# A change to a kernel

A Trainium2 kernel in raw Bass. Each change is traced through the code before it is run; then its result is given, and at the end why.

## The inputs

From the reference program:

~~~python
D_MODEL = 1024
BATCH = 1
SEQ = 512
DEPTH = 1
CHUNK = 64
SSD_HEADS = 16
SSD_HEAD_DIM = 64
SSD_INNER = SSD_HEADS * SSD_HEAD_DIM
SSD_GROUPS = 2
SSD_STATE = 128
SSD_CONV = 4
SSD_SCAN_CHUNK = CHUNK
CONV_DIM = SSD_INNER + 2 * SSD_GROUPS * SSD_STATE
SB_HEADS = 16
SB_HEAD_DIM = 64
SB_INNER = SB_HEADS * SB_HEAD_DIM
SB_BLOCK = 128
N_BRANCH = 2
IN_SIZES = (SSD_INNER, CONV_DIM, SSD_HEADS, SB_INNER, SB_INNER, SB_INNER, SB_INNER, N_BRANCH * D_MODEL)
IN_COLS = sum(IN_SIZES)
EPS = 1e-6
NSA_HEADS = 8
NSA_KV_GROUPS = 2
NSA_HEAD_DIM = 64
CMP_LEN = 32
CMP_STRIDE = 16
CMP_HIDDEN = 128
SLC_LEN = 64
N_SELECT = 16
WINDOW = 512
Q_BLOCK = 128
FORCE_SCORE = 1e4
HGRN_HEADS = 4
HGRN_KEY_DIM = 128
HGRN_VAL_DIM = 128
HGRN_CHUNK = 64
D_FF = -(-8 * D_MODEL // (3 * 256)) * 256
RMS_EPS = 1e-6
NSA_WIDTH = NSA_HEADS * NSA_HEAD_DIM
NSA_KV_WIDTH = NSA_KV_GROUPS * NSA_HEAD_DIM
HGRN_KEY_WIDTH = HGRN_HEADS * HGRN_KEY_DIM
HGRN_VAL_WIDTH = HGRN_HEADS * HGRN_VAL_DIM
def setup_inputs(seed=0):
    out = dict(first_inputs(seed))
    for name, value in second_inputs(seed + 1).items():
        if name != "x":
            out[name + "_2"] = value
    return out
def setup_inputs(seed=0):
    import zlib
    import numpy as np
    out = dict(_drawn_inputs(seed))
    spreads = {}
    factors = {'b_gate': 8.0,
     'd_skip': 2.67,
     'norm_mix_2': 6.008,
     'q_norm_2': 8.0,
     'k_norm_2': 8.0,
     'cmp_pos_k_2': 3.506,
     'hgrn_lb_logits_2': 3.363,
     'hgrn_o_norm_2': 8.0,
     'norm_ffn_2': 16.727,
     'cmp_pos_v_2': 6.54}
    for name, (base, spread) in spreads.items():
        noise = np.random.default_rng([zlib.crc32(name.encode()), seed]).standard_normal(out[name].shape)
        drawn = base * np.exp(spread * noise) if base else spread * noise
        out[name] = jnp.asarray(drawn.astype(out[name].dtype))
    for name, factor in factors.items():
        out[name] = (out[name] * factor).astype(out[name].dtype)
    return out
~~~

## The kernel

This version passes the check below. Parts that the changes do not touch are left out, as marked.

~~~python
from contextlib import ExitStack
import numpy as np
import concourse.bass as bass
from concourse import mybir
ALU = mybir.AluOpType
ACT = mybir.ActivationFunctionType
AX = mybir.AxisListType
F32 = mybir.dt.float32
F32R = mybir.dt.float32r
BF16 = mybir.dt.bfloat16
U8 = mybir.dt.uint8
P = 128
T = 512
D = 1024
NT = T // P
NK = D // P
EPS = 1e-6
NEG = -1e30
HD = 64
# ... lines 20 to 24 left out
SH = 16
# ... lines 26 to 49 left out
def plan():
    blocks, tiles, steps = [], [], []
    def tile(kind, i):
        tiles.append((kind, i))
        return len(tiles) - 1
# ... lines 55 to 61 left out
    def token(w, col, kind, half, src, k0=0, kn=NK):
# ... lines 63 to 108 left out
    for half in range(2):
# ... lines 110 to 126 left out
    rows_ = normed(["out1", "mix"])
# ... lines 128 to 149 left out
    for a, e in FFP:
        for c in range(a, e):
            steps += feature("w_gate_up", [(P * c, P), (DFF + P * c, P)], [("ff_gate", (c, c - a)), ("ff_up", (c, c - a))], "AA")
        for half in range(2):
            steps += token("w_down", 512 * half, "down", (a, half), "B", k0=a, kn=e - a)
# ... lines 155 to 158 left out
def opened(b, s):
    return [b["tiles"][j] for j, k in sliced(b, s) if k == 0 and b["kb"] == 0]
# ... lines 161 to 164 left out
READER = {"dt_t": "S", "gates_t": "S", "xbc": "S", "dt": "V", "z": "V", "k": "S", "q": "S", "v": "S", "gate": "S", "y_ssd": "V",
          "z_sb": "V", "gate2": "S", "y_sb": "V", "out1": "S", "kv": "S", "qn": "S", "kcv": "S", "gates": "S",
          "turn_qk": "S", "hi": "S", "hg": "V", "hq": "V", "hf": "V", "level": "V", "hout": "S", "out2": "V",
          "ff_gate": "V", "ff_up": "V", "down": "V"}
class Ring:
    def __init__(self, size):
        self.size, self.ends, self.count, self.at = size, [], {"V": 0, "S": 0}, {}
    def use(self, key, reader):
        self.count[reader] += 1
        self.at[key] = len(self.ends)
# ... lines 175 to 180 left out
def plan_tiles():
# ... lines 182 to 199 left out
    count = {"V": 0, "S": 0}
# ... lines 201 to 204 left out
    bank, before = {}, {}
    groups = {"turn": (4, 6, 7), "dt": (7,), "level": (2, 3), "hout": (2, 3), "turn_qk": (2, 3), "hq": (0, 1), "hf": (0, 1)}
    uses, last = {}, {}
# ... lines 208 to 210 left out
        bank[g] = banks[i % len(banks)]
        before[g] = last.get(bank[g])
        last[bank[g]] = g
# ... lines 214 to 217 left out
def plan_aux():
    ring = Ring(2)
    for s in STEPS:
        if s[0] == "xturn":
            ring.use(s, "S")
        if s[0] == "ssd_decay":
            ring.use("decay", "V")
        if s[0] == "ssd":
            _, c, part = s
            if part == 0:
                ring.use(("scores", c), "V")
            if part < 4:
                ring.use(("decay", c, part), "S")
            if part == 4:
                for g in range(2):
                    if c > 0:
                        ring.use(("y_off", c, g), "V")
                for g in range(2):
                    if c < NT - 1:
                        ring.use(("state", c, g), "V")
# ... lines 238 to 250 left out
def plan_splits():
    order, need, last = [], {}, {}
# ... lines 253 to 257 left out
    for s in STEPS:
# ... lines 259 to 266 left out
        if s[0] == "gemm":
            b = BLOCKS[s[1]]
            for j, k in sliced(b, s[2]):
                ts = [j] if b["form"] == "token" else range(NT)
                need[s[1], j, k] = max(last[b["srcs"][j], t, b["kb"] + k] for t in ts)
# ... lines 272 to 277 left out
PRODUCTS = [s for s in SPLITS if s[0] in ("tile", "merge")]
class Columns:
    def __init__(self, spans):
        self.spans, self.width = {}, 0
        for name, n in spans:
            self.spans[name] = slice(self.width, self.width + n)
            self.width += n
    def at(self, name):
        return self.spans[name]
# ... lines 287 to 293 stand in the diff
STAT = 700
BANK_LOGITS, BANK_WT, BANK_O = 4, 6, 7
LATE = min(n for n, b in enumerate(BLOCKS) if TILES[b["tiles"][0]][0] == "z_sb") + 1
LAST_DOWN = len(TILES) - 8
MERGE_AFTER = max(n for n, b in enumerate(BLOCKS) if b["w"] == "gate_sb")
TURNS = [s for s in SPLITS if s[0] in ("turn", "nsa")]
def block_of(kind):
    return min(n for n, b in enumerate(BLOCKS) if TILES[b["tiles"][0]][0] == kind)
def end_of(kind, i=None):
# ... lines 303 to 305 left out
def emit(nc, dram, spill, out):
    ctx = ExitStack()
    with ctx:
        def sb(name, shape, dt=F32):
            return ctx.enter_context(nc.sbuf_tensor(name, shape, dt))
        def sem(name):
            return ctx.enter_context(nc.semaphore(name))
        wraw = [sb(f"wraw{i}", [P, PIECE]) for i in range(2)]
        whi = [sb(f"whi{i}", [P, BLK], F32R) for i in range(2)]
        wlo = [sb(f"wlo{i}", [P, BLK], F32R) for i in range(2)]
        swraw = sb("swraw", [P, NK * 24])
        swhi = sb("swhi", [P, NK * 24], F32R)
        swlo = sb("swlo", [P, NK * 24], F32R)
        a_hi, a_lo = sb("a_hi", [P, NK, T], F32R), sb("a_lo", [P, NK, T], F32R)
        b_hi, b_lo = sb("b_hi", [P, NK, T], F32R), sb("b_lo", [P, NK, T], F32R)
        ACTS = {"A": (a_hi, a_lo), "B": (b_hi, b_lo)}
        cst = sb("cst", [P, CST.width])
# ... lines 323 to 328 stand in the diff
            n = int(np.prod(shape))
            v = arena[:, int(kb * 256):int(kb * 256) + n]
            assert kb * 256 + n <= ARENA, (kb, shape)
            if len(shape) == 2:
                v = v.rearrange("p (a b) -> p a b", b=shape[1])
            if len(shape) == 3:
                v = v.rearrange("p (a b c) -> p a b c", b=shape[1], c=shape[2])
            return v
        used = [0]
# ... lines 338 to 341 left out
        bank = [ctx.enter_context(nc.psum_tensor(f"bank{i}", [P, 512], F32)) for i in range(8)]
# ... lines 343 to 345 left out
        w2 = cst[:, P:P + 2 * HD].rearrange("p (a b) -> p a b", b=HD)
        pos = cst[:, P + 2 * HD:P + 2 * HD + CL].rearrange("p (a b) -> p a b", b=CL // 2)
        heads4 = cst[:, P + 2 * HD + CL:P + 2 * HD + CL + 4]
        one = cst[:, P + 2 * HD + CL + 4:P + 2 * HD + CL + 68]
        identb = cstb[:, CSTB.at("ident")]
        strict = cstb[:, CSTB.at("strict")]
        after = cstb[:, CSTB.at("after")]
        def V(name, i=0, n=1):
            a = VEC.at(name).start
            return vec[:, a + i:a + i + n]
        xt = mem(72, [NT, D])
        xs = mem(16, [NT, D])
        bct = mem(32, [4, T])
# ... lines 359 to 365 left out
        kf = mem(72, [NK, T])
        qf = mem(0, [NK, T])
        vt = mem(32, [NT, D])
        junks = {"x": mem(0, [NT, D]), "y": mem(52, [NT, D])}
        rows = {"x": mem(64, [D]), "y": mem(48, [D]), "mix": mem(80, [D]), "ffn": mem(0, [D])}
        craw = mem(0, [2, T])
        cacc = mem(48, [2, T])
        csig = mem(52, [2, T])
        cx = mem(56, [2, T])
        sgt = mem(68, [2, T])
        adt_hi, adt_lo = b_hi[:, 4, 0:64], b_lo[:, 4, 0:64]
        ones_r = b_hi[:, 5, 0:P]
        sb_sig = mem(48, [2, T])
        sb_fail = mem(52, [2 * 516])
        sb_w = mem(57, [3, T])
        sb_wT = mem(63, [2, T])
        zeros = mem(67.5, [1])
        small_t = {"dt": mem(12, [T]), "gates": mem(10, [T])}
        tt = mem(48, [2, T])
        mg = mem(16, [NK, T])
# ... lines 386 to 393 left out
        kcf = mem(48, [2, T])
        kc2 = mem(24, [2, 2, T])
        w1 = [mem(56, [CL // 2, P]), mem(72, [CL // 2, P])]
        qn_ = mem(32, [NT, 4, P])
        qT = mem(40, [4, T])
        kT = mem(64, [2, T])
# ... lines 400 to 402 left out
        vcd = mem(14, [2, 4, HD])
# ... lines 404 to 409 left out
        np_ = [mem(kb, [2, T]) for kb in (24, 28, 60)]
        npT = mem(56, [2, T])
# ... lines 412 to 414 left out
        hset = [[mem(kb, [T]) for kb in kbs] for kbs in ((72, 74, 76, 78), (4, 6, 8, 78))]
        hqk = [[mem(kb, [T]) for kb in kbs] for kbs in ((80, 86), (84, 82))]
# ... lines 417 to 443 left out
        s_w = [sem(f"s_w{i}") for i in range(2)]
        s_sw = sem("s_small_weights")
        s_cst, s_ident = sem("s_constants"), sem("s_identity")
        s_tri, s_hg = sem("s_decays_spread"), sem("s_hgrn_gated")
        s_x = [sem(f"s_x{t}") for t in range(NT)]
        s_row = {name: sem("s_row_" + name) for name in ROWS}
        s_yz, s_spill, s_back = sem("s_gated"), sem("s_residual_stored"), sem("s_residual_back")
        s_kc2, s_pos, s_posr = sem("s_kc_spread"), sem("s_positions_hidden"), sem("s_positions_read")
        s_hi, s_lo = sem("s_weights_hi"), sem("s_weights_lo")
        s_shi, s_slo = sem("s_small_hi"), sem("s_small_lo")
        s_blk, s_tile = sem("s_block_used"), sem("s_tile_summed")
        s_end = {"V": sem("s_tile_read_v"), "S": sem("s_tile_read_s")}
        s_split = sem("s_chunk_split")
        s_round = sem("s_chunk_rounded")
        s_sg = sem("s_sigmoid")
        s_conv, s_csig, s_cx = sem("s_conv"), sem("s_conv_sigmoid"), sem("s_conv_silu")
        s_aux = sem("s_aux_summed")
        s_auxend = {"V": sem("s_aux_read_v"), "S": sem("s_aux_read_s")}
        s_ss, s_rec, s_rt, s_norm = sem("s_squares"), sem("s_mean"), sem("s_root"), sem("s_normed")
        s_dt, s_dte, s_ex = sem("s_dt"), sem("s_dt_exp"), sem("s_decays")
        s_xd = sem("s_x_dt")
# ... lines 465 to 470 stand in the diff
        s_out = sem("s_stored")
        s_hid4, s_hidz = sem("s_hidden_repeated"), sem("s_hidden_zero")
        s_late, s_hc = sem("s_late_constants"), sem("s_hgrn_constants")
        s_hid, s_gelu, s_kc, s_kct, s_kcr, s_vcd = (sem("s_hidden"), sem("s_gelu"), sem("s_kc"), sem("s_kc_turned"),
                                                    sem("s_kc_read"), sem("s_vc_ready"))
        s_cqk, s_cs, s_ce, s_cp, s_ctr, s_cpt = (
            sem("s_cmp_logits"), sem("s_cmp_shifted"), sem("s_cmp_exp"), sem("s_cmp_weights"), sem("s_cmp_turned"),
            sem("s_cmp_wT"))
        s_nqk, s_nmx, s_np, s_nw, s_ntr, s_npt, s_npv, s_nm = (
            sem("s_nsa_logits"), sem("s_nsa_max"), sem("s_nsa_exp"), sem("s_nsa_weights"), sem("s_nsa_turned"),
            sem("s_nsa_wT"), sem("s_nsa_summed"), sem("s_nsa_out"))
        s_nf = sem("s_nsa_factors")
        s_hlb, s_hlev = sem("s_lower"), sem("s_hgrn_operands")
# ... lines 484 to 491 left out
        def piece(n, i):
            return slice(PIECE * i, min(PIECE * i + PIECE, width(n)))
# ... lines 494 to 502 left out
        def sigmoid_ready(g):
            if READER[TILES[g][0]] == "S":
                return ended(g)
            return s_sg, sum(READER[TILES[x][0]] == "V" for x in SIG_TILES[:SIG_TILES.index(g) + 1])
        def end_sem(kind):
            who, n = end_of(kind)
            return s_end[who], n
# ... lines 510 to 518 left out
        def _(sp):
            by_token = lambda ap: ap.rearrange("(a p) d -> p a d", p=P)
            for t in range(NT):
                if t == 2:
                    sp.dma_start(cst[:, :], dram["cst"]).then_inc(s_ident, 16)
                    sp.dma_start(rows["x"], dram["norm_pre"]).then_inc(s_row["x"], 16)
                sp.dma_start(xt[:, t, :], by_token(dram["x"])[:, t, :]).then_inc(s_x[t], 16)
            sp.dma_start(swraw[:, 0:NK * SH], dram["w_dt"]).then_inc(s_sw, 16)
            for n in range(NB):
# ... lines 528 to 535 left out
                if n == block_of("z") + 3:
                    sp.wait_ge(s_yd, 4 * NT)
                    sp.wait_ge(s_xd, 2 * NT)
                    sp.dma_start(rows["y"], dram["ssd_norm"]).then_inc(s_row["y"], 16)
                if n == LATE:
                    sp.wait_ge(s_pv, SH * NT)
                    sp.dma_start(xres, by_token(dram["x"])).then_inc(s_res, 16)
                    sp.dma_start(npost, dram["norm_post"]).then_inc(s_res, 16)
                if n == LATE + 2:
                    sp.dma_start(rows["mix"], dram["norm_mix"]).then_inc(s_row["mix"], 16)
# ... lines 546 to 559 left out
                if n == block_of("out2"):
# ... lines 561 to 564 left out
                    sp.dma_start(rows["ffn"], dram["norm_ffn"]).then_inc(s_row["ffn"], 16)
            for half in range(2):
                for t in range(NT):
                    sp.wait_ge(*ended(LAST_DOWN + 4 * half + t))
                    cols = slice(512 * half, 512 * half + 512)
# ... lines 570 to 572 left out
        def _(pe):
            def mm(o, lhsT, rhs, start, stop, **kw):
                return nc.tensor.matmul(o, lhsT, rhs, start=start, stop=stop, **kw)
# ... lines 576 to 588 left out
            def gemm(n, s):
# ... lines 590 to 596 left out
                for j, k in sliced(b, s):
# ... lines 598 to 603 left out
                    kk = b["kb"] + k
                    if b["form"] == "feature":
                        w = slice(256 * k + P * j, 256 * k + P * j + P)
                        pairs = [(whi[slot][:, w], xh[:, k, :]), (whi[slot][:, w], xl[:, k, :]),
                                 (wlo[slot][:, w], xh[:, k, :])]
                    else:
                        w, ts = slice(512 * k, 512 * k + 512), slice(P * j, P * j + P)
                        pairs = [(xh[:, kk, ts], whi[slot][:, w]), (xh[:, kk, ts], wlo[slot][:, w]),
                                 (xl[:, kk, ts], whi[slot][:, w])]
                    for i, (l, r) in enumerate(pairs):
                        last = mm(ps[:, :], l, r, kk == 0 and i == 0, kk == b["total"] - 1 and i == 2)
# ... lines 615 to 618 left out
            def turn(name, t, half, g):
                src = {"x": xt, "y": xs, "mix": xn, "hgrn": mixt, "ffn": xn}[name]
                if (name, t, half) == ("x", 0, 0):
# ... lines 622 to 624 left out
                c0 = 512 * half if name != "hgrn" else 0
# ... lines 626 to 638 left out
            def small_turn(kind, g, cols):
                pe.wait_ge(*end_sem(kind + "_t"))
# ... lines 641 to 683 left out
            def cmp(qt, i):
                if i == 0:
# ... lines 686 to 691 left out
                    for h in range(NH):
                        g, r = divmod(h, 4)
                        rows_ = slice(HD * g, HD * g + HD)
# ... lines 695 to 705 left out
            def nsa(u):
                def turned(v, b):
# ... lines 708 to 715 left out
                    for b_ in both:
                        for kb in range(kend // P):
                            o = kend * b_ + P * kb if kend <= 256 else P * kb
                            last = nc.tensor.transpose(bank[BANK_WT][:, o:o + P], np_[v % 3][:, b_, P * kb:P * kb + P], ident)
                    last.then_inc(s_ntr, len(both))
                def summed(v, b):
                    qt, h = divmod(v, NH)
                    out_ = bank[BANK_O]
                    if h == 0 and b == 0:
# ... lines 725 to 729 left out
                        mm(out_[:, :], identb, zerob[:, 0:1].to_broadcast([P, 512]), True, False, skip_group_check=True)
                        for c in range(4):
                            mm(out_[:, P * c:P * c + P], vcd[:, c // 2, 2 * (c % 2):2 * (c % 2) + 2, :].rearrange("p a b -> p (a b)"),
                               cpT[:, qt, c // 2, :], False, False, skip_group_check=True)
                    pe.wait_ge(s_npt, 2 * v + b + 1)
                    o = out_[HD * (h % 2):HD * (h % 2) + HD, P * (h // 2):P * (h // 2) + P]
                    for kb in range(qt + 1):
                        end = kb == qt and b == 1 and h == NH - 1
                        last = mm(o, vst[:, kb, P * b + HD * (h // 4):P * b + HD * (h // 4) + HD],
                                  npT[:, b, P * kb:P * kb + P], False, end, skip_group_check=True)
                    last.then_inc(s_npv, 1)
                v, w = u - NSA_LAG, u - NSA_LAG - 1
                if u < UNITS:
                    qt, h = divmod(u, NH)
                    g, r = divmod(h, 4)
                    rows_, kend = slice(HD * g, HD * g + HD), P * (qt + 1)
# ... lines 746 to 751 left out
                    if kend <= 256:
                        ps = bank[BANK_LOGITS + u % 2][:, 0:2 * kend].rearrange("p (a b) -> p a b", b=kend)
                        mm(ps, qT[rows_, r, P * qt:P * qt + P], kT[rows_, :, 0:kend], True, False)
                        mm(ps[:, :, kend - P:kend], identb, after.unsqueeze(1).to_broadcast([P, 2, P]), False, True)                            .then_inc(s_nqk, 2)
                    else:
                        for b in range(2):
                            ps = nsa_logits(u, b)
                            mm(ps, qT[rows_, r, P * qt:P * qt + P], kT[rows_, b, 0:kend], True, False)
                            mm(ps[:, kend - P:kend], identb, after, False, True).then_inc(s_nqk, 1)
# ... lines 761 to 768 left out
            def level(h, n, g):
# ... lines 770 to 773 left out
                if n == 0:
                    last = mm(ps[:, :], one[:, 0:1].to_broadcast([P, P]), k_, True, True)
                elif n == 1:
                    last = mm(ps[:, 1:T:2], one[:, 0:1].to_broadcast([P, P]), k_[:, 1:T:2], True, True)
                elif w < P:
                    up = lambda ap: ap.rearrange("p (a b c) -> p a b c", b=2, c=w)[:, :, 1, :]
                    rows_ = HD if w == HD else P
                    for t in range(NT):
                        ts = slice(P * t, P * t + P)
                        last = mm(up(ps[0:rows_, ts]), k_[:, P * t:P * t + rows_], up(q_[:, ts]), True, True)
                elif w == P:
                    for i in range(2):
                        last = mm(ps[:, P * i:P * i + P], k_[:, 2 * P * i:2 * P * i + P],
                                  q_[:, 2 * P * i + P:2 * P * i + 2 * P], True, True)
                else:
                    for i in range(2):
                        last = mm(ps[:, 256 * i:256 * i + 256], k_[:, P * i:P * i + P], q_[:, 256:512], True, True)
                last.then_inc(s_tile, 1)
            def hout(h, g):
# ... lines 793 to 795 left out
                for t in range(NT):
                    for s_ in range(t + 1):
# ... lines 798 to 803 left out
                        last = mm(bank[BANK[g]][:, P * t:P * t + P], lhs, hit[:, s_, P * h:P * h + P], s_ == 0, s_ == t)
# ... lines 805 to 812 left out
            def ssd_decay():
                pe.wait_ge(s_dt, 1)
                ps = free_aux("decay")
                mm(ps[:, 0:64], tri, adt, True, True)
                mm(ps[:, 64:128], ones, adt, True, True).then_inc(s_aux, 1)
            def ssd(c, part):
                ts = slice(P * c, P * c + P)
                def y_diag(j):
# ... lines 821 to 825 left out
                    for i in range(4):
                        h = 4 * j + i
                        last = mm(bank[6 + j // 2][:, (h % 8) * HD:(h % 8) * HD + HD], ee[:, j % 2, i, :],
                                  xdt[:, c % 2, h * HD:h * HD + HD], True, True)
                    last.then_inc(s_yd, 1)
                if part == 0:
                    pe.wait_ge(s_cx, XC)
                    ps = free_aux(("scores", c))
                    for g in range(2):
                        last = mm(ps[:, P * g:P * g + P], bct[:, g, ts], bct[:, 2 + g, ts], True, True)
                    last.then_inc(s_aux, 1)
                if part < 4:
                    pe.wait_ge(s_cst, 32)
                    ps = free_aux(("decay", c, part))
                    mm(ps[:, :], identb, after.unsqueeze(1).to_broadcast([P, 4, P]), True, False)
                    n = 4 * c + part
                    pe.wait_ge(s_tri, n + 1)
                    mm(ps[:, :], ones_r, b_hi[:, n % 4, :], False, False)
                    mm(ps[:, :], ones_r, b_lo[:, n % 4, :], False, True).then_inc(s_aux, 1)
                    if part >= 1:
                        y_diag(part - 1)
                if part == 4:
                    if c > 0:
                        pe.wait_ge(s_st, 2 * c)
                        for g in range(2):
                            ps = free_aux(("y_off", c, g))
                            mm(ps[:, :], bct[:, 2 + g, ts], state[:, g, :], True, True).then_inc(s_aux, 1)
                    y_diag(3)
                    if c < NT - 1:
                        pe.wait_ge(s_xd, 2 * c + 2)
                        for g in range(2):
                            ps = free_aux(("state", c, g))
                            mm(ps[:, :], btok[:, c, P * g:P * g + P], xdd[:, 512 * g:512 * g + 512], True, True)\
                                .then_inc(s_aux, 1)
# ... lines 860 to 873 stand in the diff
                    pe.wait_ge(s_wgt, v + 1)
                    if v >= 1:
                        pe.wait_ge(s_wT, v)
                    for kb in range(v % NT + 1):
                        last = nc.tensor.transpose(bank[BANK_WT][:, P * kb:P * kb + P], sb_w[:, v % 3, P * kb:P * kb + P], ident)
                    last.then_inc(s_tr, 1)
# ... lines 880 to 891 stand in the diff
                if s[0] == "gemm":
                    gemm(*s[1:])
                if s[0] == "turn":
                    turn(*s[1:])
                if s[0] == "small":
                    small_block(s[1], s[2], SH if s[1] == "dt" else 24)
                if s[0] == "smallturn":
                    small_turn(s[1], s[2], SH if s[1] == "dt" else 24)
                if s[0] == "qkturn":
# ... lines 901 to 919 left out
                if s[0] == "sb":
                    stick(s[1])
        @block.scalar
        def _(act):
# ... lines 924 to 937 left out
            def round_small(kind):
                cols = NK * (SH if kind == "dt" else 24)
# ... lines 940 to 943 left out
            def sigmoid(g, kind, i):
# ... lines 945 to 949 left out
                if kind in ("gate", "gate2"):
                    bias = V("b_gate", i + (8 if kind == "gate2" else 0))
# ... lines 952 to 958 left out
            def tile(g):
# ... lines 960 to 981 left out
                if kind == "kv":
                    src = ps[:, :].rearrange("p (a b c) -> p a b c", b=2, c=P)
                    pair = lambda ap: ap.rearrange("p (a b) -> p a b", b=P)
                    A(pair(kst[:, i[0], :]), src[:, :, 0, :], ACT.Copy)
                    A(pair(vst[:, i[0], :]), src[:, :, 1, :], ACT.Copy).then_inc(s_end["S"], 1)
                if kind == "qn":
                    A(qt_[:, i[0], :], ps[:, :], ACT.Copy).then_inc(s_end["S"], 1)
                if kind == "kcv":
                    A(kcf[:, i, :], ps[:, :], ACT.Copy).then_inc(s_end["S"], 1)
                    if i == 1:
                        act.wait_ge(*ended(g))
                        for g_ in range(NG):
                            for later in range(2):
                                act.dma_start(kc2[HD * later:HD * later + HD, :, g_, 0:T - later],
                                              kcf[HD * g_:HD * g_ + HD, :, later:T]).then_inc(s_kc2, 16)
                if kind == "hi":
                    A(hit[:, i[0], :], ps[:, :], ACT.Copy).then_inc(s_end["S"], 1)
                if kind == "k":
                    A(kf[:, i, :], ps[:, :], ACT.Copy).then_inc(s_end["S"], 1)
                if kind == "q":
                    A(qf[:, i, :], ps[:, :], ACT.Copy).then_inc(s_end["S"], 1)
                if kind == "v":
                    t, half = i
                    A(vt[:, t, 512 * half:512 * half + 512], ps[:, :], ACT.Copy).then_inc(s_end["S"], 1)
                if kind == "out1":
                    t, half = i
                    A(oraw[:, t, 512 * half:512 * half + 512], ps[:, :], ACT.Copy)
                    if i == (0, 0):
                        act.wait_ge(s_mg, NK)
                    link(A(sgt[:, 0, :], ps[:, :], ACT.Square, accum_out=sso[:, 2 * t + half:2 * t + half + 1]))
                    act.sem_inc(s_end["S"], 1)
# ... lines 1013 to 1017 left out
            def norm(name, t):
# ... lines 1019 to 1027 left out
                if name == "y":
                    for g in range(2):
                        cols = slice(512 * g, 512 * g + 512)
# ... lines 1031 to 1034 left out
            def turn(name, t, half, g):
                act.wait_ge(s_tile, DONE[g])
                A(ACTS[FILLS[name]][0][:, 4 * half:4 * half + 4, P * t:P * t + P],
                  bank[BANK[g]][:, :].rearrange("p (a b) -> p a b", b=P), ACT.Copy).then_inc(s_round, 1)
            def stick(u):
                if u < SH * NT:
                    kend = P * (u % NT + 1)
                    act.wait_ge(s_qk, u + 1)
# ... lines 1043 to 1057 left out
            def dt_part(i):
                if i == 1:
                    act.wait_ge(s_dte, 1)
                    A(t64[1], t64[1], ACT.Exp).then_inc(s_ex, 1)
                    A(aexp, V("a_log", 0, SH), ACT.Exp).then_inc(s_ex, 1)
# ... lines 1063 to 1068 left out
            def compress(i):
# ... lines 1070 to 1077 left out
                if i == 3:
                    act.wait_ge(s_kct, 1)
                    A(kcT, bank[4][:, 0:32], ACT.Copy, scale=V("k_norm", 0)).then_inc(s_kcr, 1)
# ... lines 1081 to 1117 left out
            for s in STEPS:
# ... lines 1119 to 1141 left out
                if s[0] == "qkturn":
# ... lines 1143 to 1145 left out
                    A(dst, bank[BANK[g]][:, :], ACT.Copy,
                      scale=V("q_norm") if i < 4 else V("k_norm", i - 3)).then_inc(s_end["S"], 1)
# ... lines 1148 to 1199 left out
        def _(dve):
# ... lines 1201 to 1242 left out
            def tile(g):
# ... lines 1244 to 1251 left out
                if kind == "z":
                    t, half = i
# ... lines 1254 to 1258 left out
                    dve.wait_ge(s_yz, 4 * half + t + 1)
                    dve.sem_inc(s_end["V"], 1)
                if kind in ("y_ssd", "y_sb"):
# ... lines 1262 to 1265 left out
                    if kind == "y_ssd":
                        v.tensor_tensor(mg[:, i, :], ps[:, :], sg, ALU.mult).then_inc(s_end["V"], 1)
                    else:
# ... lines 1269 to 1271 left out
                        dve.sem_inc(s_end["V"], 1)
                if kind == "hg":
                    dve.wait_ge(*sigmoid_ready(g))
                    link(v.tensor_tensor(hgt[:, i[0], :], ps[:, :], sgt[:, SIG_TILES.index(g) % 2, :], ALU.mult))
                    dve.sem_inc(s_end["V"], 1)
                    dve.wait_ge(s_norm, norm_no("hgrn", i[0]))
                    v.tensor_tensor(mixt[:, i[0], :], mixt[:, i[0], :], hgt[:, i[0], :], ALU.mult).then_inc(s_hg, 1)
                if kind == "hq":
# ... lines 1280 to 1284 left out
                    v.tensor_tensor(hset[i % 2][0], ps[:, :], sgt[:, SIG_TILES.index(g) % 2, :], ALU.mult)\
                        .then_inc(s_end["V"], 1)
                if kind == "hf":
# ... lines 1288 to 1291 left out
                    dve.sem_inc(s_end["V"], 1)
# ... lines 1293 to 1296 left out
                if kind in ("out2", "down"):
                    t, half = i if kind == "out2" else (i[0], i[1][1])
# ... lines 1299 to 1302 left out
                    v.tensor_tensor(x, x, ps[:, :], ALU.add).then_inc(s_end["V"], 1)
                if kind == "ff_gate":
# ... lines 1305 to 1307 left out
                    dve.sem_inc(s_end["V"], 1)
                if kind == "ff_up":
# ... lines 1310 to 1314 left out
                    dve.sem_inc(s_end["V"], 1)
                    dve.wait_ge(s_tround, p + 1)
                    v.tensor_tensor(b_lo[:, i[1], :], tt[:, p % 2, :], f32(b_hi[:, i[1], :]), ALU.subtract).then_inc(s_split, 1)
                if kind == "z_sb":
# ... lines 1319 to 1321 left out
                    if i == 0:
                        dve.wait_ge(s_tr, SH * NT)
                        dve.wait_ge(s_o, SH * NT)
                    link(v.tensor_tensor(sgt[:, k % 2, :], ps[:, :], sgt[:, k % 2, :], ALU.mult))
                    v.tensor_tensor(tt[:, p % 2, :], qf[:, i, :], sgt[:, k % 2, :], ALU.mult).then_inc(s_t, 1)
                    dve.wait_ge(s_t, T_READY[p])
                    dve.sem_inc(s_end["V"], 1)
# ... lines 1329 to 1416 left out
            def cmp(qt, i):
# ... lines 1418 to 1432 left out
                if i == 1:
# ... lines 1434 to 1436 left out
                    if qt == 0:
                        dve.wait_ge(*end_sem("gates"))
# ... lines 1439 to 1497 left out
            def read(h, n):
# ... lines 1499 to 1520 left out
                ins.then_inc(s_end["V"], 1)
            def dt_part(i):
                if i == 0:
# ... lines 1524 to 1526 left out
                    link(v.tensor_tensor(t64[0].rearrange("p (a b) -> p a b", b=SH),
                                         bank[BANK[g]][:, 0:64].rearrange("p (a b) -> p a b", b=SH),
                                         V("dt_bias", 0, SH).unsqueeze(1).to_broadcast([P, NT, SH]), ALU.add))
                    dve.sem_inc(s_end["V"], 1)
# ... lines 1531 to 1540 left out
            def dt_end():
                dve.wait_ge(s_ex, 3)
                link(v.tensor_tensor(dt_, t64[0], t64[1], ALU.add))
                v.scalar_tensor_tensor(adt.rearrange("p (a b) -> p a b", b=SH), dt_.rearrange("p (a b) -> p a b", b=SH),
                                       -1.0, aexp.unsqueeze(1).to_broadcast([P, NT, SH]), ALU.mult, ALU.mult).then_inc(s_dt, 1)
# ... lines 1546 to 1550 left out
            def ssd_decay():
# ... lines 1552 to 1557 left out
                dve.sem_inc(s_auxend["V"], 1)
# ... lines 1559 to 1561 left out
            def ssd(c, part):
                if part == 0:
# ... lines 1564 to 1566 left out
                    dve.sem_inc(s_auxend["V"], 1)
# ... lines 1568 to 1571 left out
                if part == 4:
                    bc = lambda t, g: t[:, SH * c + 8 * g:SH * c + 8 * g + 8].unsqueeze(2).to_broadcast([P, 8, HD])
                    if c > 0:
                        for g in range(2):
# ... lines 1576 to 1578 left out
                            dve.sem_inc(s_auxend["V"], 1)
# ... lines 1580 to 1589 left out
                    if c < NT - 1:
                        for g in range(2):
# ... lines 1592 to 1602 left out
                            dve.sem_inc(s_auxend["V"], 1)
            def stick(u):
                if u < SH * NT:
# ... lines 1606 to 1621 left out
                if 0 <= o:
                    h, qt = divmod(o, NT)
                    rows_ = slice(HD * (h % 2), HD * (h % 2) + HD)
                    dve.wait_ge(s_pv, o + 1)
                    v.tensor_copy(qf[rows_, h // 2, P * qt:P * qt + P], bank[BANK_O][rows_, P * (o % 4):P * (o % 4) + P]).then_inc(s_o, 1)
            for s in STEPS:
# ... lines 1628 to 1633 left out
                if s[0] == "turn":
                    split_turned(s, FILLS[s[1]], slice(4 * s[3], 4 * s[3] + 4), s[2], bank[BANK[s[4]]])
# ... lines 1636 to 1640 left out
                if s[0] == "pos":
                    v.tensor_scalar(V("q_norm"), V("q_norm"), SCALE, None, ALU.mult)
                    v.tensor_tensor(lbs, V("lower", 0, 4), V("lower", 4, 4), ALU.subtract).then_inc(s_hlb, 1)
# ... lines 1644 to 1666 left out
                if s[0] == "sb":
# ... lines 1668 to 1673 left out
        def _(pool):
            g_ = nc.gpsimd
            h16 = lambda ap: ap.rearrange("p (a b) -> p a b", b=HD)
            def decays(n):
                if n == 0:
                    pool.wait_ge(s_dt, 2)
                if n >= 4:
                    pool.wait_ge(s_aux, AUX.at[("decay", (n - 4) // 4, (n - 4) % 4)] + 1)
                for part_, a_ in ((b_hi, adt_hi), (b_lo, adt_lo)):
                    last = g_.tensor_tensor(part_[:, n % 4, :].rearrange("p (a b) -> p a b", b=P),
# ... lines 1684 to 1689 stand in the diff
                if s[0] == "ssd" and s[2] < 4 and 4 * s[1] + s[2] + 1 < 4 * NT:
                    decays(4 * s[1] + s[2] + 1)
                if s[0] == "ssd" and s[2] == 0:
                    c = s[1]
                    bc = lambda t: t[:, SH * c:SH * c + SH].unsqueeze(2).to_broadcast([P, SH, HD])
                    if c == 0:
                        pool.wait_ge(s_dt, 3)
                        pool.wait_ge(s_auxend["S"], 10)
                        pool.wait_ge(s_cx, XC)
                    if c >= 2:
                        pool.wait_ge(s_yd, 4 * c - 4)
                    g_.tensor_tensor(h16(xdt[:, c % 2, :]), h16(xs[:, c, :]), bc(dt_), ALU.mult).then_inc(s_xd, 1)
                    if 1 <= c:
                        pool.wait_ge(s_st, 2 * c)
                    if c < NT - 1:
                        g_.tensor_tensor(h16(xdd), h16(xs[:, c, :]), bc(dtend), ALU.mult).then_inc(s_pc, 1)
                        pool.wait_ge(s_pc, c + 1)
                    pool.wait_ge(s_xd, 2 * c + 1)
                    g_.tensor_tensor(h16(xs[:, c, :]), h16(xs[:, c, :]), V("d_skip", 0, SH).unsqueeze(2).to_broadcast([P, SH, HD]),
                                     ALU.mult).then_inc(s_xd, 1)
                if s[0] == "nsa" and 1 <= s[1] <= UNITS:
                    u = s[1] - 1
                    w = np_[u % 3][:, :, 0:P * (u // NH + 1)]
                    pool.wait_ge(s_nf, u + 1)
                    g_.tensor_tensor(w, w, f2[:, 2 * (u % 2):2 * (u % 2) + 2].unsqueeze(2).to_broadcast(list(w.shape)), ALU.mult)\
                        .then_inc(s_nw, 1)
# ... lines 1716 to 1721 stand in the diff
def lay_out(x, norm_pre, w_in, b_gate, conv_w, conv_b, dt_bias, a_log, d_skip, ssd_norm, w_ssd_proj, w_sb_proj,
            w_out, norm_post, norm_mix_2, w_in_2, q_norm_2, k_norm_2, cmp_pos_k_2, cmp_pos_v_2, cmp_k_w1_2, cmp_k_w2_2,
            cmp_v_w1_2, cmp_v_w2_2, hgrn_lb_logits_2, hgrn_o_norm_2, w_out_2, norm_ffn_2, w_gate_up_2, w_down_2):
    w = {"w_in": (w_in[0],), "gate_ssd": (w_in[0], w_ssd_proj[0]), "gate_sb": (w_in[0], w_sb_proj[0]), "w_out": (w_out[0],),
         "w_in_2": (w_in_2[0],), "w_out_2": (w_out_2[0],), "w_gate_up": (w_gate_up_2[0],), "w_down": (w_down_2[0],)}
    blk = np.zeros((NB, P, BLK), w_in.dtype)
    for n, b in enumerate(BLOCKS):
        src = w[b["w"]]
        parts = []
        for i, (c0, cn) in enumerate(b["spans"]):
            m = src[min(i, len(src) - 1)]
            parts.append(m[P * b["k0"]:P * (b["k0"] + b["kn"]), c0:c0 + cn].reshape(b["kn"], P, cn))
        joined = np.concatenate(parts, axis=2).transpose(1, 0, 2).reshape(P, -1)
        blk[n, :, :joined.shape[1]] = joined
    cols = lambda a: a.reshape(-1, P).T
    rows = lambda a: np.broadcast_to(a.reshape(1, -1), (P, a.size))
    vec = np.empty((P, VEC.width), x.dtype)
    conv = conv_w[0].reshape(TAPS, XC, P).transpose(2, 1, 0).reshape(P, XC * TAPS)
# ... lines 1740 to 1746 stand in the diff
    i, j = np.arange(P)[:, None], np.arange(P)[None, :]
    cst[:, CST.at("ident")] = i == j
    cst[:, CST.at("tri")] = i <= j
    cst[:, CST.at("ones")] = 1.0
    bf = mybir.dt.np(BF16)
    cstb = np.empty((P, CSTB.width), bf)
    cstb[:, CSTB.at("ident")] = i == j
    cstb[:, CSTB.at("strict")] = np.where(j < i, 0.0, NEG)
    cstb[:, CSTB.at("after")] = np.where(i <= j, 0.0, NEG)
    small = lambda m, c0, n: m[:, c0:c0 + n].reshape(NK, P, n).transpose(1, 0, 2).reshape(P, NK * n)
    w1 = lambda m: m[0].reshape(CL // 2, P, P).transpose(1, 0, 2).reshape(P, CL // 2 * P)
    cst2 = np.zeros((P, CST2.width), x.dtype)
    cst2[:, CST2.at("w2")] = np.concatenate([cmp_k_w2_2[0], cmp_v_w2_2[0]], axis=1)
    cst2[:, CST2.at("pos")] = np.concatenate([m[0].reshape(CL // 2, P).T for m in (cmp_pos_k_2, cmp_pos_v_2)], axis=1)
    cst2[:, CST2.at("one")] = 1.0
    cst2[:, CST2.at("heads")] = i // 32 == np.arange(4)[None, :]
    upto = np.where(j <= i, 0.0, NEG).astype(bf)
    token = np.arange(T).reshape(NT, P).T[:, :, None]
    ends = (CS * np.arange(32) + CL - 1)[None, None, :]
    cmask = np.where(ends <= token, 0.0, NEG).astype(np.float32)
    cmask[:, :, 31] = (token >= CL - 1)[:, :, 0]
    halves = np.zeros((P, 6, 256), np.float32)
    t = np.arange(T)
    for n in range(6):
        up = t[(t >> n) & 1 == 1]
        s = np.arange(P)[:, None]
        halves[:, n, :] = (s >> (n + 1) == (up % P)[None, :] >> (n + 1)) & ((s >> n) & 1 == 0)
    return {"x": x[0], "wblk": blk, "vec": vec, "cst": cst, "cstb": cstb, "w_dt": small(w_in[0], DT0, SH),
            "w_gates": small(w_in_2[0], GL0, 24), "norm_post": rows(norm_post[0]), "w1k": w1(cmp_k_w1_2),
            "w1v": w1(cmp_v_w1_2), "cst2": cst2, "upto": upto, "cmask": cmask.reshape(P, P),
            "halves": halves.reshape(P, 6 * 256), "onorm": rows(hgrn_o_norm_2[0]), "norm_pre": rows(norm_pre[0]),
            "ssd_norm": rows(ssd_norm[0]), "norm_mix": rows(norm_mix_2[0]), "norm_ffn": rows(norm_ffn_2[0])}
def kernel(**inputs):
# ... lines 1780 to 1782 left out
    arrays = {name: np.ascontiguousarray(a) for name, a in lay_out(**inputs).items()}
    dram = {name: nc.dram_tensor("in_" + name, a.shape, mybir.dt.from_np(a.dtype), kind="ExternalInput").ap()
            for name, a in arrays.items()}
    out = nc.dram_tensor("out", (T, D), F32, kind="ExternalOutput").ap()
    spill = nc.dram_tensor("spill", (T, D), F32).ap()
    emit(nc, dram, spill, out)
    r = run_bass_kernel_spmd(nc, [{"in_" + name: a for name, a in arrays.items()}], core_ids=[0])
    return r.results[0]["out"].reshape(1, T, D)
~~~

## The check

Each version is built for the chip and then run in the instruction-level simulator with its race detector on. The run must end, and the outputs must be finite and agree with the reference within bounds. A version can fail by a data race, a semaphore race, a deadlock, NaN or inf, wrong values, a read of memory that it has not written, or a refusal by the build. The simulator fills memory that was never written with NaN and refuses most reads of bytes that still belong to an earlier tile.

## Change 1, to the kernel above

~~~diff
--- before.py
+++ after.py
@@ -287,7 +287,7 @@
 CST = Columns([("ident", P), ("tri", P), ("ones", P)])
 CSTB = Columns([("ident", P), ("strict", P), ("after", P)])
 VEC = Columns([("b_gate", 16), ("conv_w", 48), ("conv_b", 12), ("dt_bias", 16), ("a_log", 16), ("d_skip", 16),
-               ("q_norm", 1), ("k_norm", 3), ("lower", 8)])
+               ("q_norm", 1), ("k_norm", 3), ("lower", 8), ("half", 2)])
 CST2 = Columns([("w2", 2 * HD), ("pos", CL), ("heads", 4), ("one", 64)])
 CMASK0 = 572
 ARENA = 22528
@@ -323,6 +323,7 @@
         cstb = sb("cstb", [P, CSTB.width], BF16)
         vec = sb("vec", [P, VEC.width])
         zerob = sb("zerob", [P, 2], BF16)
+        qz = sb("qz", [P, 2, T])
         stat = sb("stat", [P, STAT])
         arena = sb("arena", [P, ARENA])
         def mem(kb, shape):
@@ -465,6 +466,7 @@
         s_attn, s_yd, s_y, s_st = sem("s_ssd_attn"), sem("s_y_diag"), sem("s_y_read"), sem("s_state")
         s_qk, s_sig, s_scan, s_wgt = sem("s_logits"), sem("s_sb_sigmoids"), sem("s_sb_products"), sem("s_sb_weights")
         s_tr, s_wT, s_pv, s_o = sem("s_sb_turned"), sem("s_sb_wT"), sem("s_sb_summed"), sem("s_sb_out")
+        s_qz = sem("s_query_padded")
         s_t, s_tround, s_mg = sem("s_product"), sem("s_product_rounded"), sem("s_merged")
         s_res, s_zero = sem("s_residual"), sem("s_zero")
         s_vc, s_ac, s_pc = sem("s_vector_chain"), sem("s_scalar_chain"), sem("s_pool_chain")
@@ -860,14 +862,16 @@
             def stick(u):
                 if u < SH * NT:
                     h, qt = divmod(u, NT)
-                    rows, kend = slice(HD * (h % 2), HD * (h % 2) + HD), P * (qt + 1)
+                    kend = P * (qt + 1)
                     if u >= 2:
                         pe.wait_ge(s_sig, u - 1)
+                    if qt == 0:
+                        pe.wait_ge(s_qz, h + 1)
                     ps = bank[BANK_LOGITS + u % 2]
                     if u == 0:
                         pe.wait_ge(*end_sem("v"))
                         need_split(max(SPLITS.index(x) for x in SPLITS if x[:2] == ("turn", "y")) + 1)
-                    mm(ps[:, 0:kend], qf[rows, h // 2, P * qt:P * qt + P], kf[rows, h // 2, 0:kend], True, False)
+                    mm(ps[:, 0:kend], qz[:, h % 2, P * qt:P * qt + P], kf[:, h // 2, 0:kend], True, False)
                     mm(ps[:, kend - P:kend], identb, strict, False, True).then_inc(s_qk, 1)
                 v = u - SB_LAG
                 if 0 <= v < SH * NT:
@@ -880,12 +884,12 @@
                 v = u - SB_LAG - 1
                 if 0 <= v < SH * NT:
                     h, qt = divmod(v, NT)
-                    rows = slice(HD * (h % 2), HD * (h % 2) + HD)
+                    pair = slice(P * (h // 2), P * (h // 2) + P)
                     pe.wait_ge(s_wT, v + 1)
                     if v >= 1:
                         pe.wait_ge(s_o, v)
                     for kb in range(qt + 1):
-                        last = mm(bank[BANK_O][rows, P * (v % 4):P * (v % 4) + P], vt[:, kb, h * HD:h * HD + HD],
+                        last = mm(bank[BANK_O][:, P * (v % 4):P * (v % 4) + P], vt[:, kb, pair],
                                   sb_wT[:, v % 2, P * kb:P * kb + P], kb == 0, kb == qt)
                     last.then_inc(s_pv, 1)
             for s in STEPS:
@@ -1684,6 +1688,10 @@
                                             tri.unsqueeze(1).to_broadcast([P, 4, P]),
                                             f32(a_[:, 4 * n:4 * n + 4]).unsqueeze(2).to_broadcast([P, 4, P]), ALU.mult)
                 last.then_inc(s_tri, 1)
+            def pad_query(h):
+                if h >= 2:
+                    pool.wait_ge(s_qk, NT * (h - 1))
+                g_.tensor_scalar(qz[:, h % 2, :], qf[:, h // 2, :], V("half", h % 2), None, ALU.mult).then_inc(s_qz, 1)
             for s in STEPS:
                 if s[0] == "ssd_decay":
                     decays(0)
@@ -1716,6 +1724,11 @@
                 if s[0] == "sb" and s[1] < SH * NT:
                     u = s[1]
                     kend = P * (u % NT + 1)
+                    if u == 0:
+                        pool.wait_ge(*end_sem("q"))
+                        pad_query(0)
+                    if u % NT == 0 and u // NT + 1 < SH:
+                        pad_query(u // NT + 1)
                     pool.wait_ge(s_scan, u + 1)
                     w = sb_w[:, u % 3, 0:kend]
                     g_.tensor_tensor(w, w, sb_sig[:, u % 2, 0:kend], ALU.mult).then_inc(s_wgt, 1)
@@ -1740,7 +1753,7 @@
     for name, v in dict(b_gate=cols(b_gate[0]), conv_w=conv, conv_b=cols(conv_b[0]),
                         dt_bias=rows(dt_bias[0]), a_log=rows(a_log[0]),
                         d_skip=rows(d_skip[0]),
-                        q_norm=np.tile(q_norm_2[0].reshape(HD, 1), (2, 1)), k_norm=np.tile(k_norm_2[0].T, (2, 1)),
+                        q_norm=np.tile(q_norm_2[0].reshape(HD, 1), (2, 1)), k_norm=np.tile(k_norm_2[0].T, (2, 1)), half=np.arange(P)[:, None] // HD == np.arange(2)[None, :],
                         lower=np.concatenate([cols(hgrn_lb_logits_2[0]), cols(hgrn_lb_logits_2[1])], axis=1)).items():
         vec[:, VEC.at(name)] = v
     cst = np.empty((P, CST.width), np.float32)
~~~

### Trace

1. The hunks in order.
 - `VEC` gains `("half", 2)`, so `vec` grows from 136+16 = 152 to 154 columns. (16+48+12+16+16+16+1+3+8 = 136 is the old total; step 2 settles the count.)
 - New SBUF tensor `qz` [128, 2, 512] fp32.
 - New semaphore `s_qz`.
 - PE `stick`, logits: new wait on `s_qz`; the stationary operand is now `qz[:, h % 2, ...]` and the moving operand is `kf[:, h // 2, ...]`, both on 128 partitions. Banks are 4 and 5.
 - PE `stick`, sum: output `bank[7][:, ...]` on 128 partitions, stationary `vt[:, kb, pair]`.
 - Pool: `pad_query(h)` writes `qz`, reads `qf` and `V("half")`, and increments `s_qz`.
 - Pool `sb` step: calls `pad_query`.
 - `lay_out`: fills `half`.

2. Correction to step 1. The printed names add up to 16+48+12+16+16+16+1+3+8 = 136, so `vec` goes from 136 to 138 columns, which is 8 bytes. The `half` columns sit after `lower`, so no earlier column moves. In `lay_out`, `//` binds before `==`, so `np.arange(P)[:, None] // HD == np.arange(2)[None, :]` is [128, 2]. Column 0 is 1 on partitions 0-63 and column 1 is 1 on 64-127. The bools are stored as 1.0 and 0.0, and the loop covers every name of `VEC`.

3. Space. `qz` adds 2·512·4 = 4096 bytes per partition. The printed sizes are: four activation tensors 65536, `arena` 90112, `stat` 2800, `cst` 1536, `cstb` 768, `vec` 552, the small weights 3·768 = 2304, and `zerob` 4. With `qz` that is 167708. `wraw`, `whi` and `wlo` add 8·`PIECE` + 16·`BLK` bytes, and both constants are left out. The feature form indexes 256·8 = 2048 columns, so `BLK` is at least 2048, or 32768 bytes, giving 200476. The Trainium skill's SBUF page gives about 208 KiB usable, which leaves about 12,300 for `wraw`. A `PIECE` of 1024 fits. A `PIECE` equal to a 2048 block would not, though `piece` cuts blocks into pieces, which suggests a smaller one. The total cannot be formed; this stays a residual risk.

4. Values of the logits. For head h, `qz[:, h % 2, :]` is `qf[:, h // 2, :]` times a 0/1 mask keeping rows 64·(h%2) onward, the rows of the old operand. The other 64 partitions contribute 0 times a `kf` value. h=0 keeps rows 0-63 of slice 0, h=7 keeps rows 64-127 of slice 3, and h=15 keeps rows 64-127 of slice 7. The zero terms are harmless if both factors are finite. `kf` holds the other head's keys, which the old code also read for that head.

5. Is `qf` written before `pad_query(0)`? Pool runs `pool.wait_ge(*end_sem("q"))`, and the q tiles are ACT copies with `.then_inc(s_end["S"], 1)`. The body of `end_of` is left out; called without an index it is used as the end of a whole kind, as in PE's `end_sem("v")`. Later pads follow this wait in Pool's program.

6. Does DVE overwrite a query before it is padded? DVE writes `qf[rows_, h // 2, ...]` from `bank[BANK_O]` after `s_pv >= o + 1`. `pad_query(1)` reads all partitions of slice 0, and o=0 overwrites rows 0-63 of slice 0. At u=0 Pool issues `pad_query(0)` and `pad_query(1)`, and only then the product with `.then_inc(s_wgt, 1)`. PE's transpose of v=0 waits `s_wgt >= 1`, its sum waits `s_wT >= 1`, and DVE waits `s_pv >= 1`. The question is whether `s_wgt` = 1 proves the earlier Pool read is finished.

7. The Trainium skill's GPSIMD page says each Q7 core takes its share of N+1 only after its share of N, and that an instruction completes when all eight cores are done. So completion of the product implies that every core left `pad_query(1)`. That page's warning is about a Pool instruction reading another core's partitions, whereas the later user here is DVE behind a completion semaphore. The write by o=0 is ordered.

8. Middle and last trips. `pad_query(h)` is issued at u = 4(h-1). For h=7 that is u=24, the first unit of head 6, and the pad reads slice 3, rows 0-63 of which head 6 overwrites from o=24. That o=24 needs `s_wgt >= 25`, incremented after the pad. For h=8 (u=28) slice 4 has no output yet. For h=15 (u=56), o=56 needs `s_wgt >= 57`, again after the pad. At u=60 the test `u // NT + 1 < SH` is 16 < 16, so no pad follows. All sixteen pads read untouched queries.

9. Reuse of a `qz` slot. `pad_query(h)` for h >= 2 waits `s_qk >= 4(h-1)`. PE increments `s_qk` once per unit, so for h=2 the value 4 means units 0-3, all of head 0, are done. For h=15 the value 56 covers heads 0-13. The slot's last reader is head h-2. PE had also waited `s_qz >= h-1` before those reads, so the two Pool writes of a slot are ordered too.

10. PE side: at qt=0 it waits `s_qz >= h + 1`. Only Pool increments `s_qz`, once per head in program order, so value h+1 means pads 0..h are done. An earlier arrival of h+2 does no harm. Units with qt = 1..3 follow that wait on PE.

11. Could the waits form a cycle? PE unit 4h needs the pad issued in Pool's unit 4(h-1). Pool's wait there is for PE logits through unit 4(h-1)-1, and its earlier `s_scan` waits concern earlier units only. At u=0 Pool's pads need only ACT's q copies, which depend on projections ahead of the sticks. For h=2, Pool at u=4 needs logits of unit 3, and PE reaches unit 4 without needing Pool's unit 4 product. Each wait points backward.

12. `V("half")` is first read on Pool at `sb` 0. The load of `vec` is left out; Pool already reads `V("d_skip")` of the same tensor in the `ssd` steps, behind `s_cx` and `s_dt`. DVE's later in-place change touches only the `q_norm` column.

13. Legality of the pad: all operands are in SBUF, fp32, starting at partition 0, with a [128, 1] scalar. Pool touches no PSUM. The argument order matches DVE's `v.tensor_scalar(V("q_norm"), V("q_norm"), SCALE, None, ALU.mult)`. The Trainium skill does not state pointer-scalar rules for GpSimd.

14. The sum. `pair` for h=5 is columns 256-383, and output rows 64-127 come from columns 320-383 = h·64 onward, the rows DVE copies. Rows 0-63 hold head 4's values under head 5's weights and are never copied. Output is [128, 128] fp32, within one bank.

15. Does the wider write destroy an unread result or a partial sum? PE waits `s_o >= v` before unit v, so every earlier result has been copied out, including v-4 in the same column slot. `kb == 0` clears bits over bank 7 on all four quadrants instead of two, per the Trainium skill's PSUM page. No other group is open: each closes at `kb == qt` before the next starts. DVE's copy of v-1 is over by `s_o`, so no bank collision arises.

16. Handover of bank 7: `y_diag` and the "turn" group use it beforehand on 128 partitions, and `need_split(... ("turn", "y") ...)` at u=0 stands before v=0. Afterwards `z_sb` waits `s_o >= SH * NT`. `vt` is covered by `end_sem("v")`, and the old code already read all its columns.

17. Removed names: both local `rows` in PE's `stick` are gone, and the transposes printed between them use neither.

18. Weighing. The riskiest new access is `pad_query(h)` for odd h, reading the half of `qf` that DVE replaces with head h-1's output. It is closed by the `s_wgt` increment that follows it on Pool, with DVE's `dve.wait_ge(s_pv, o + 1)` downstream. What remains is the unseen `PIECE` in the space sum. The forecast is a pass.

Verdict before the run: it passes the check (chance of passing: 88 in 100).

### Result

The version passed the check. It also gave the right result on a Trainium2 chip.

## Why change 1 passed

A near version failed with a data race:

~~~text
RaceCondition: Serialization hazard (Pool instruction with Q7 core 0 reading SBUF partitions 64-79 then Pool instruction with Q7 core 4 reading SBUF partitions 64-79): the earlier instruction is Pool instruction #52 and engine Pool is only synchronized with Pool instructions through #51 when the current instruction issues; two Q7 cores both reading, or both writing, the same 16 SBUF partitions at the same time can corrupt data and hang the Pool engine (seen on trn2 hardware). Make the Pool engine wait for the earlier instruction's completion before it issues the current one.
Earlier instruction:
[cut]
~~~

From that version to this one (the hunks that bear on the fault; one other is left out):

~~~diff
--- before.py
+++ after.py
@@ -288,5 +288,5 @@
 CSTB = Columns([("ident", P), ("strict", P), ("after", P)])
 VEC = Columns([("b_gate", 16), ("conv_w", 48), ("conv_b", 12), ("dt_bias", 16), ("a_log", 16), ("d_skip", 16),
-               ("q_norm", 1), ("k_norm", 3), ("lower", 8)])
+               ("q_norm", 1), ("k_norm", 3), ("lower", 8), ("half", 2)])
 CST2 = Columns([("w2", 2 * HD), ("pos", CL), ("heads", 4), ("one", 64)])
 CMASK0 = 572
@@ -1690,8 +1690,7 @@
                 last.then_inc(s_tri, 1)
             def pad_query(h):
-                rows_ = slice(HD * (h % 2), HD * (h % 2) + HD)
                 if h >= 2:
                     pool.wait_ge(s_qk, NT * (h - 1))
-                g_.tensor_copy(qz[rows_, h % 2, :], qf[rows_, h // 2, :]).then_inc(s_qz, 1)
+                g_.tensor_scalar(qz[:, h % 2, :], qf[:, h // 2, :], V("half", h % 2), None, ALU.mult).then_inc(s_qz, 1)
             for s in STEPS:
                 if s[0] == "ssd_decay":
@@ -1728,7 +1727,4 @@
                     if u == 0:
                         pool.wait_ge(*end_sem("q"))
-                        g_.memset(qz[HD:P, 0, :], 0.0).then_inc(s_qzero, 1)
-                        g_.memset(qz[0:HD, 1, :], 0.0).then_inc(s_qzero, 1)
-                        pool.wait_ge(s_qzero, 2)
                         pad_query(0)
                     if u % NT == 0 and u // NT + 1 < SH:
@@ -1758,5 +1754,5 @@
                         dt_bias=rows(dt_bias[0]), a_log=rows(a_log[0]),
                         d_skip=rows(d_skip[0]),
-                        q_norm=np.tile(q_norm_2[0].reshape(HD, 1), (2, 1)), k_norm=np.tile(k_norm_2[0].T, (2, 1)),
+                        q_norm=np.tile(q_norm_2[0].reshape(HD, 1), (2, 1)), k_norm=np.tile(k_norm_2[0].T, (2, 1)), half=np.arange(P)[:, None] // HD == np.arange(2)[None, :],
                         lower=np.concatenate([cols(hgrn_lb_logits_2[0]), cols(hgrn_lb_logits_2[1])], axis=1)).items():
         vec[:, VEC.at(name)] = v
~~~

The easiest place to break is the Pool sequence at `sb` unit 0: `pad_query(0)`, `pad_query(1)`, then the product `g_.tensor_tensor(w, w, sb_sig[...])`, with no Pool wait on `pad_query(1)`. What keeps it right is `g_.tensor_scalar(qz[:, h % 2, :], qf[:, h // 2, :], V("half", h % 2), ...)`. Every operand starts at partition 0, so core k handles partitions 16k to 16k+15 in the pads and in the product, and no two cores share a group.

The near version used `tensor_copy(qz[rows_, ...], qf[rows_, ...])`. For odd h the operand starts at 64, and cores are counted from there, so core 0 reads 64-79. The product starts at 0, so its core 4 reads 64-79. That is the message's order, core 0 then core 4. Likely #51 is `pad_query(0)` and #52 `pad_query(1)`: the product's `s_scan` wait traces back to PE's `s_qz >= 1`, which proves only the first pad. The two memsets read nothing and were followed by `pool.wait_ge(s_qzero, 2)`.

The mask from `half` zeroes the other head's rows at full height, so no memset or offset start is needed. The deciding rule, that two cores must not read the same 16 partitions unsynchronised, comes from the message.

The trace in hindsight. The forecast was right. Steps 6 and 7 decided the order of pad, product and DVE overwrite, and they hold. Step 13 recorded that the pad starts at partition 0, but only as legality; the trace did not ask which Q7 core reads which partitions, the risk the near version shows.

Step 1 is false: "`vec` grows from 136+16 = 152 to 154 columns". The widths add up to 136, so it grows to 138, as step 2 says.

Step 3 rested on the unprinted `PIECE` and `BLK`, step 5 on the body of `end_of`, step 12 on the load of `vec`. The pass settles the space doubt and the pointer-scalar doubt of step 13; for the chip, the correct run there does.

To carry over. When a change adds Pool instructions on a partition slice, count the Q7 cores from each operand's start partition, and check that Pool instructions without a completion wait or an explicit drain between them do not have different cores both reading, or both writing, the same 16 partitions. A full-height masked operation starting at 0 keeps the cores aligned.
